# A change to a kernel

A Trainium2 kernel in Tile. Each change is traced through the code before it is run; then its result is given, and at the end why.

## The inputs

From the reference program:

~~~python
D_MODEL = 1024
BATCH = 1
SEQ = 512
DEPTH = 2
GRID_W = 64
CTX_LEN = 256
A_GROUPS = 4
A_GROUP_DIM = 128
A_WIDTH = A_GROUPS * A_GROUP_DIM
B_WIDTH = 512
CONV_WIDTH = 31
CONV_PAD = (CONV_WIDTH - 1) // 2
AB_IN = A_WIDTH + 2 * B_WIDTH
AB_MIX = A_WIDTH + B_WIDTH
C_HEADS = 4
C_KV_HEADS = 2
C_GROUP = C_HEADS // C_KV_HEADS
C_HEAD_DIM = 128
C_WIDTH = C_HEADS * C_HEAD_DIM
C_KV_WIDTH = C_KV_HEADS * C_HEAD_DIM
D_HEADS = 4
D_NOPE = 128
D_ROPE = 64
D_V = 128
Q_LORA = 384
KV_LORA = 256
D_WIDTH = D_HEADS * D_V
CD_IN = C_WIDTH + 2 * C_KV_WIDTH + Q_LORA + KV_LORA + D_ROPE
CD_SPLITS = [C_WIDTH, C_WIDTH + C_KV_WIDTH, C_WIDTH + 2 * C_KV_WIDTH,
             C_WIDTH + 2 * C_KV_WIDTH + Q_LORA, C_WIDTH + 2 * C_KV_WIDTH + Q_LORA + KV_LORA]
CD_MIX = C_WIDTH + D_WIDTH
Q_BLOCK = 128
ROPE_THETA = 10000.0
N_GROUPS = 4
EXPERTS_PER_GROUP = 8
N_EXPERTS = N_GROUPS * EXPERTS_PER_GROUP
TOP_K = 2
EXPERT_FF = 512
EXPERT_BLOCK = 128
N_MOD = 6
RMS_EPS = 1e-6
~~~

The reference program's inputs, by name, type and shape:

~~~text
x: float32 [1, 512, 1024]
c: float32 [1, 1024]
ctx: float32 [1, 256, 1024]
c_ctx: float32 [1024]
mod_w: float32 [2, 1024, 6144]
mod_b: float32 [2, 6144]
norm_mix_g: float32 [2, 1024]
norm_ffn_g: float32 [2, 1024]
w_in_ab: float32 [1, 1024, 1536]
conv_w: float32 [1, 31, 512]
conv_b: float32 [1, 512]
conv_norm_g: float32 [1, 512]
w_out_ab: float32 [1, 1024, 1024]
w_in_cd: float32 [1, 1024, 1728]
q_norm_g: float32 [1, 128]
k_norm_g: float32 [1, 128]
cq_norm_g: float32 [1, 384]
ckv_norm_g: float32 [1, 256]
w_uq: float32 [1, 384, 768]
w_ukv: float32 [1, 256, 1024]
w_out_cd: float32 [1, 1024, 1024]
router_grp_w: float32 [2, 1024, 4]
router_grp_b: float32 [2, 4]
router_exp_w: float32 [2, 1024, 32]
router_exp_b: float32 [2, 32]
exp_w_gate: float32 [2, 32, 1024, 512]
exp_w_up: float32 [2, 32, 1024, 512]
exp_w_down: float32 [2, 32, 512, 1024]
final_norm_g: float32 [1024]
~~~

## The kernel

This version passes the check below. Parts that the changes do not touch are left out, as marked.

~~~python
import math
from contextlib import ExitStack
import concourse.bass as bass
import concourse.tile as tile
from concourse import mybir
F32 = mybir.dt.float32
F32R = mybir.dt.float32r
BF = mybir.dt.bfloat16
I32 = mybir.dt.int32
AF = mybir.ActivationFunctionType
ALU = mybir.AluOpType
AX = mybir.AxisListType
PSUM = bass.MemoryType.PSUM
P = 128
D = 1024
KD = D // P
NX = 512
NC_ = 256
NT = NX + NC_
EPS = 1e-6
FF = 512
NE = 32
SEG = ((0, NX), (NX, NC_))
# ... lines 24 to 27 left out
C_TOK = 57
C_G4 = 63
C_E8 = 67
C_ODD = 75
C_BLK = 83
C_TKL = 95
C_Q0 = 55
# ... lines 35 to 40 stand in the diff
    def __getattr__(self, name):
        f = getattr(self.eng, name)
        def run(*a, **k):
            i = f(*a, **k)
            self.tc.keep_in_program_order(i)
            return i
        return run
class Kern:
    def __init__(self, ctx, tc, A, out):
        self.ctx, self.tc, self.nc, self.A, self.out = ctx, tc, tc.nc, A, out
        self.n = 0
        self.dbg = None
        self.bg = []
        self.manual = False
        self.turn, self.whole, self.fixed = 7, True, False
    def nm(self, s):
        self.n += 1
        return f"{s}_{self.n}"
    def ps(self, hold=False):
        self.turn += not hold
        if self.whole and not hold and self.turn % 8 == 0:
            return self.bank()
        return self.psum.tile([P, 512], F32, name=self.nm("ps"), tag="ps")
    def bank(self):
        return self.psg.tile([P, 512], F32, name=self.nm("psg"), tag="psg")
    def split(self, pool, src, shape, tag, eng="v", lo_tag=None, dep=None):
        nc = self.nc
        hi = pool.tile(list(shape), F32R, name=self.nm("hi"), tag=tag)
        lo = pool.tile(list(shape), F32R, name=self.nm("lo"), tag=lo_tag or tag)
        i = nc.scalar.activation(hi, src, AF.Copy)
        if dep is not None:
            self.after(i, dep.ins.name)
        if eng == "v":
            nc.vector.tensor_tensor(lo, src, hi, op=ALU.subtract)
# ... lines 75 to 83 left out
    def mm3(self, outs, lhs, rhss, start, stop):
        T = Pinned(self.tc, self.nc.tensor) if self.fixed else self.nc.tensor
        lh, ll = lhs
        n = len(outs)
        for o, (rh, rl) in zip(outs, rhss):
            T.matmul(o, lh, rh, start=start, stop=False)
        for o, (rh, rl) in zip(outs, rhss):
            T.matmul(o, lh, rl, start=False, stop=False)
        for o, (rh, rl) in zip(outs, rhss):
            T.matmul(o, ll, rh, start=False, stop=stop)
    def setup(self):
        nc, tc, A = self.nc, self.tc, self.A
        E = self.ctx.enter_context
        self.const = E(tc.tile_pool(name="const", bufs=1))
        self.psum = E(tc.tile_pool(name="psum", bufs=7, space=PSUM))
        self.psg = E(tc.tile_pool(name="psg", bufs=1, space=PSUM))
        c = self.const
        self.cc = c.tile([P, KD, 2], F32, name="cc")
        nc.sync.dma_start(out=self.cc, in_=A["cc"])
        self.XT = []
        for k in range(KD):
            t = c.tile([P, NT], F32, name=f"xt{k}")
            self.XT.append(t)
        for k in range(KD):
            nc.sync.dma_start(out=self.XT[k], in_=A["xT"][k])
        self.cols = c.tile([P, NCOL], F32, name="cols")
        nc.sync.dma_start(out=self.cols, in_=A["cols"])
# ... lines 111 to 121 left out
        self.cst = c.tile([P, NCST], F32, name="cst")
        self.ident = self.cst[:, K_ID:K_ID + P]
# ... lines 124 to 126 left out
        dp = self.ctx.enter_context(tc.tile_pool(name="dram", bufs=1, space=bass.MemoryType.DRAM))
        self.h2d = [dp.tile([NT + 1, D], F32, name="h2d0"), dp.tile([NX + 1, D], F32, name="h2d1")]
        self.yd = [dp.tile([2 * NT, D], F32, name="yd0"), dp.tile([2 * NX, D], F32, name="yd1")]
# ... lines 130 to 133 left out
        for _ in self.mod_vec_g(*a):
# ... lines 135 to 138 left out
        held, po = [], None
# ... lines 140 to 154 left out
    def mod_mm(self, po, w, k, nt, pin=False):
# ... lines 156 to 163 left out
    def mod_fin(self, po, l, v, t0, nt, dep=None):
# ... lines 165 to 175 left out
        po = self.ps(True)
# ... lines 177 to 193 left out
    def rstd_g(self, pool, tag, src, segs, dim, more=0):
# ... lines 195 to 211 left out
        for _ in range(more):
# ... lines 213 to 229 left out
        for _ in range(n):
# ... lines 231 to 236 left out
    def norm_split(self, pool, tag, r, a, sh, segs, ks=range(KD), hp=None, htag=None):
        nc = self.nc
        n = segs[-1][0] + segs[-1][1]
        H, todo = [], []
        for k in [*ks, None]:
            if k is not None:
                t = pool.tile([P, n], F32, name=self.nm("nt"), tag=tag)
                hi = (hp or pool).tile([P, n], F32R, name=self.nm("hh"), tag=htag or tag)
# ... lines 245 to 252 left out
            if k is not None:
                todo = [(lo, t, slice(o, o + w), sh[:, k, v:v + 1], hi) for v, (o, w) in enumerate(segs)]
        return H
    def add_gated(self, m, ps, o, w, g, v):
        x = self.XT[m][:, o:o + w]
        self.nc.vector.scalar_tensor_tensor(x, ps[:, :w], g[:, m, v:v + 1], x, op0=ALU.mult, op1=ALU.add)
    def out_proj(self, *a):
        for _ in self.out_proj_g(*a):
# ... lines 261 to 278 left out
    def phase_a(self):
        nc, tc, A = self.nc, self.tc, self.A
        rt = ExitStack()
        rtp = rt.enter_context(tc.tile_pool(name="rtA", bufs=8, side="right"))
        stg = rt.enter_context(tc.tile_pool(name="stgA", bufs=4, side="right"))
        wsp = rt.enter_context(tc.tile_pool(name="wspA", bufs=6, side="right"))
        with ExitStack() as es:
            E = es.enter_context
# ... lines 287 to 293 left out
            H = []
# ... lines 295 to 382 left out
            pa = []
# ... lines 384 to 386 left out
                    x = act.tile([P, NT], F32, name=self.nm("pa"), tag="a3")
# ... lines 388 to 392 left out
            CX, CC = [], []
            for t in range(4):
                CX.append(rtp.tile([P, 516], F32, name=self.nm("tx"), tag="rt"))
                nc.sync.dma_start(out=CX[t], in_=A["dftx"][t])
            for t in range(2):
                CC.append(act.tile([P, 512], F32, name=self.nm("tc"), tag="a3"))
                nc.sync.dma_start(out=CC[t], in_=A["dftt"][t])
            Y, U = [], []
# ... lines 401 to 414 left out
            mid = [self.ps(True) for _ in range(2)]
            for po, ts, n, tab in ((mid[0], range(4), 258, CX), (mid[1], range(4, 6), 256, CC)):
                fourier([(po[32 * g:32 * g + 1], 0, g, slice(64, 65)) for g in range(4)], ts, n, tab)
            half = slice(0, 64), slice(64, P)
# ... lines 419 to 444 left out
            og = self.out_proj_g(stg, wsp, "w_out", range(4), Y, SEG, self.mod[0, 2], 0)
# ... lines 446 to 458 left out
            src = cv
# ... lines 460 to 494 left out
    def phase_c(self, pss):
        self.turn = 2
        nc, tc, A = self.nc, self.tc, self.A
        V, S, T = nc.vector, nc.scalar, nc.tensor
        rt = ExitStack()
        rtp = rt.enter_context(tc.tile_pool(name="rtC", bufs=8, side="right"))
        stg = rt.enter_context(tc.tile_pool(name="stgC", bufs=3, side="right"))
        wsp = rt.enter_context(tc.tile_pool(name="wspC", bufs=6, side="right"))
        with ExitStack() as es:
            E = es.enter_context
            pool = lambda n, b: E(tc.tile_pool(name=n, bufs=b, reuse_waits="tile"))
# ... lines 506 to 511 left out
                raw = stg.tile([P, n], F32, name=self.nm("wc"), tag="stg")
# ... lines 513 to 516 left out
            ahead = {i: wload("w_cd", i * D, (KD, P), self.squared) for i in order[:1]}
# ... lines 518 to 528 left out
            H = self.norm_split(a3, "a3", r, a1, self.mod[1, 0], SEG)
# ... lines 530 to 604 left out
            def trans_unit(u):
# ... lines 606 to 611 left out
                for b in range(2):
                    po = self.ps()
                    for j in range(3):
                        kt = 3 * b + j
# ... lines 616 to 620 left out
            def value_unit(u):
                hv, out, qh = u["half"], u["out"], u["qt"] // 2
                if qh == 0:
                    op, ot = u["pool"]
# ... lines 625 to 634 left out
            def units(q, k, vs, vc, scale, out, pool, **rope):
                us, half = [], None
                for qt in range(4):
                    if qt % 2 == 0:
                        half = {}
# ... lines 640 to 715 left out
            def mla_qr(hp):
# ... lines 717 to 720 left out
                for i in range(2):
                    own, other = slice(64 * i, 64 * i + 64), slice(64 - 64 * i, 128 - 64 * i)
# ... lines 723 to 781 left out
    def moe(self, l, segs, outp, rt, last=False):
        self.turn = 7 - l
        nc, tc, A = self.nc, self.tc, self.A
        V, S, T, G = nc.vector, nc.scalar, nc.tensor, nc.gpsimd
        n = segs[-1][0] + segs[-1][1]
        nt = n // P
        nv = len(segs)
        sh2, gate = self.mod[l, 3], self.mod[l, 5]
        h2d, yd = self.h2d[l], self.yd[l]
        vt = lambda t_: 0 if t_ < NX // P else 1
        with ExitStack() as es:
            E = es.enter_context
            ring = E(tc.tile_pool(name=f"ring{l}", bufs=7, reuse_waits="tile"))
            wp = E(tc.tile_pool(name=f"moep{l}", bufs=1, reuse_waits="tile"))
            shared = [None]
            def slot(w=4096, dt=F32):
                return ring.tile([P, w], dt, name=self.nm("ring"), tag="ring")
            def keep(shape, dt=F32, tag=None, bufs=1, q=0):
                nm = self.nm("mk")
                if tag is None:
                    return wp.tile([P] + list(shape), dt, name=nm, tag=nm)
                if shared[0] is not None:
                    if (tag, q) not in shared[0]:
                        shared[0][tag, q] = wk.tile([P] + list(shape), dt, name=nm, tag=tag, bufs=bufs)
                    return shared[0][tag, q]
                return wk.tile([P] + list(shape), dt, name=nm, tag=tag, bufs=bufs)
# ... lines 808 to 817 left out
            hs = slot()
            off = [0]
            sm = lambda *shape: carve(hs, off, *shape)
            a2 = self.mod_scale(l, 4, C_FFNG)
            zb = keep([256], BF)
            V.memset(zb, 0.0)
# ... lines 824 to 832 stand in the diff
            idb = self.ident[:, None, :].to_broadcast([P, KD, P])
            cb = sm(nv, 36)
            sm0 = off[0]
            ssum, sqb, qv = sm(n), sm(n), sm(nv, 36)
            rwa, rws = [], []
            for v in range(nv):
                rwa.append(sm(KD, 36))
            sm1 = off[0]
            for v in range(nv):
                rws.append(sm(KD, 36))
                V.tensor_tensor(rwa[v], rw, bck(a2[:, :, v], 36), op=ALU.mult)
                V.tensor_tensor(rws[v], rw, bck(sh2[:, :, v], 36), op=ALU.mult)
            da, dsh = [None] * nv, [None] * nv
            def diag(X, dst, col):
                X.tensor_tensor(dst, idb, bck(col, P), op=ALU.mult)
            def logit_shift():
                pcb = self.ps()
                for v in range(nv):
                    q = qv[:, v, :]
                    V.tensor_reduce(q, rws[v].rearrange("p k e -> p e k"), axis=AX.X, op=ALU.add)
                    V.tensor_tensor(q, q, rb, op=ALU.add)
                    T.matmul(pcb[:, 36 * v:36 * v + 36], self.ones, q, start=True, stop=True)
                V.tensor_copy(cb.rearrange("p v c -> p (v c)"), pcb[:, :36 * nv])
                off[0] = sm1
# ... lines 857 to 873 stand in the diff
                    next(lg_, None)
            pG = self.ps(True)
            T.matmul(pG[:, :37 * nt], zb[:, 0:P], zb[:, :37 * nt], start=True, stop=False)
            G3 = pG[:, :37 * nt].rearrange("p (t c) -> p t c", c=37)
            def stats(k):
                for t_ in range(nt):
                    T.matmul(G3[:, t_, 0:36], self.XT[k][:, P * t_:P * t_ + P], rwa[vt(t_)][:, k, :], start=False, stop=False)
                if k == 0:
                    S.activation(ssum, self.XT[k][:, :n], AF.Square)
# ... lines 883 to 887 left out
            for _ in outp():
                if m:
                    stats(m - 1)
                m += 1
                if m == 3:
                    load(6 if nv == 2 else 5)
                    logit_shift()
# ... lines 895 to 907 stand in the diff
                G.memset(xs, 0.0)
                G.memset(xg, 0.0)
            stats(KD - 1)
            if nv == 2:
                load(1)
            self.exp_set()
            shr = [keep([D], tag="xt", bufs=2) for _ in range(nv if nv == 2 else 0)]
            def shift_rows(v, hh):
                po = self.ps()
                T.matmul(po, self.ones, dsh[v][:, 4 * hh:4 * hh + 4, :].rearrange("p k c -> p (k c)"), start=True, stop=True)
# ... lines 918 to 924 stand in the diff
                    for q in range(4):
                        k = 4 * hh + q
                        if nv == 1:
                            T.transpose(po[:, P * q:P * q + P], self.XT[k][:, P * t_:P * t_ + P], self.ident)
                        else:
                            T.matmul(po[:, P * q:P * q + P], self.XT[k][:, P * t_:P * t_ + P], da[vt(t_)][:, k, :], start=True, stop=True)
                    pos_.append(po)
                tms[t_] = (tm, pos_, [])
            def evac(t_, hh, X):
                tm, pos_, done = tms[t_]
                cs_ = slice(512 * hh, 512 * hh + 512)
# ... lines 936 to 1002 left out
            og = sm(nt, 4)
# ... lines 1004 to 1025 left out
            RH = keep([2, nt, 192], BF)
# ... lines 1027 to 1076 left out
            for q in range(2):
                x = keep([nt, P], BF, tag="Sx", bufs=2)
                for t_ in range(nt):
                    V.tensor_scalar(x[:, t_, :], iota, pos[:, nt * q + t_:nt * q + t_ + 1], None, op0=ALU.is_equal)
                oh.append(x)
            V.tensor_tensor(rs, rk, ck, op=ALU.subtract)
            def placed(c):
                po = self.ps()
                for q in range(2):
                    for t_ in range(nt):
                        T.matmul(po[:, :c.stop - c.start], oh[q][:, t_, :], RH[:, q, t_, c], start=t_ == 0 and q == 0, stop=t_ == nt - 1 and q == 1)
                return po
# ... lines 1089 to 1102 stand in the diff
                eng[0] = nc.sync
            G.memset(RH[:, 0, :, 160:192], 0.0)
            G.tensor_scalar(RH[:, 1, :, 160:192], O[:, 1], float(n), None, op0=ALU.mult)
            ge = sm(nt, 4)
            V.tensor_tensor(ge, Gl, bc(gm, 4), op=ALU.subtract)
            S.activation(ge, ge, AF.Exp)
            ex = sm(nt)
            V.tensor_tensor(ex, m2, m1, op=ALU.subtract)
            S.activation(ex, ex, AF.Exp)
            gs = sm(nt)
# ... lines 1113 to 1126 left out
            pb = placed(slice(64, 192))
            tb = keep([32])
            V.tensor_reduce(tb, third(pb[:, 0:96]), axis=AX.X, op=ALU.add)
            def out_rows(dst, ids, choice):
                x = sm(ids.shape[-1])
                V.tensor_scalar(x, ids, 0.0, 8192.0, op0=ALU.is_lt, op1=ALU.mult)
                V.tensor_tensor(x, x, ids, op=ALU.add)
                V.tensor_tensor(dst, x, choice, op=ALU.add)
# ... lines 1135 to 1140 stand in the diff
                    pw = self.ps()
                    T.matmul(pw[:, :32], self.cst[:, K_PRM + P * q:K_PRM + P * q + P], tb, start=True, stop=True)
                    V.tensor_copy(wd[:, q], pw[:, :32])
            cnt = keep([32])
            V.tensor_copy(cnt, pc[:, :32])
            nbf = keep([4, 32])
            ov = keep([32])
            V.tensor_tensor(ov, cnt, capf, op=ALU.subtract)
            bm = keep([32, 12], tag="S")
            V.tensor_tensor(bm, ov[:, :, None].to_broadcast([P, 32, 12]), ccol(C_BLK, 12, 32), op=ALU.is_gt)
            V.tensor_reduce(nbf[:, 0], bm, axis=AX.X, op=ALU.add)
            V.tensor_tensor(nbf[:, 1], cnt, capf, op=ALU.min)
            V.tensor_scalar(nbf[:, 1], nbf[:, 1], 64.0, None, op0=ALU.is_gt)
            two = lambda q: nbf[:, q].rearrange("p (a b) -> p a b", b=2)
# ... lines 1155 to 1161 stand in the diff
            V, S, T, G = nc.vector, nc.scalar, Pinned(tc, nc.tensor), nc.gpsimd
            self.whole = False
            rsk = rs.rearrange("p (k t) -> p k t", k=2)
            def spill_ids(cur, c):
                pq = self.ps()
                for q in range(2):
                    d = rsk[:, q]
                    if cur is not None:
                        d = keep([nt], tag="rd")
                        V.tensor_scalar(d, rsk[:, q], cur, None, op0=ALU.subtract)
                    x = keep([nt, P], BF, tag="Sx", bufs=2)
                    V.tensor_tensor(x, self.cst[:, K_I64:K_I64 + P][:, None, :].to_broadcast([P, nt, P]), bc(d, P), op=ALU.is_equal)
                    for t_ in range(nt):
                        r_ = RH[:, q, t_, :][:, c]
                        T.matmul(pq[:, :r_.shape[-1]], x[:, t_, :], r_, start=q == 0 and t_ == 0, stop=q == 1 and t_ == nt - 1)
                return pq
            def spill_cols(f, i, pq, w):
                V.tensor_reduce(f[:, 0], pq[:, 0:2 * w].rearrange("p (h e) -> p e h", h=2), axis=AX.X, op=ALU.add)
                V.tensor_copy(i[:, 0], f[:, 0])
                V.tensor_scalar(f[:, 0], f[:, 0], -1.0, None, op0=ALU.add)
                V.tensor_reduce(f[:, 1], third(pq[:, 2 * w:5 * w]), axis=AX.X, op=ALU.add)
                V.tensor_scalar(f[:, 2], f[:, 0], 0.0, 8192.0, op0=ALU.is_lt, op1=ALU.mult)
                V.tensor_tensor(f[:, 2], f[:, 2], f[:, 0], op=ALU.add)
                V.tensor_tensor(i[:, 1], f[:, 2], pq[:, 5 * w:6 * w], op=ALU.add)
# ... lines 1186 to 1195 stand in the diff
                xt = keep([KD, np_], tag=tag, bufs=bufs)
                for hh in range(2):
                    po = self.ps()
                    for q in range(4):
                        k = 4 * hh + q
                        T.transpose(po[:, np_ * q:np_ * q + np_], src[rows, P * k:P * k + P], self.ident[rows, rows])
                    dst = xt[:, 4 * hh:4 * hh + 4, :]
                    sv = po[:, :4 * np_].rearrange("p (q c) -> p q c", q=4)
                    if nv == 1:
                        for q in range(4):
                            k = 4 * hh + q
                            if hh:
                                V.tensor_scalar(xt[:, k, :], po[:, np_ * q:np_ * q + np_], a2[:, k, 0:1], sh2[:, k, 0:1], op0=ALU.mult, op1=ALU.add)
                            else:
                                S.activation(xt[:, k, :], po[:, np_ * q:np_ * q + np_], AF.Identity, bias=sh2[:, k, 0:1], scale=a2[:, k, 0:1])
                    elif hh:
                        V.tensor_copy(dst, sv)
# ... lines 1213 to 1248 stand in the diff
                    d, p = dst[64 * i:64 * i + 64, 512 * dh:512 * dh + 512], pd[64 * dh:64 * dh + 64, :]
                    if add:
                        V.tensor_tensor(d, p, d, op=ALU.add)
                    else:
                        S.activation(d, p, AF.Copy)
            def combine(ms, yh, yl, sel):
                for m in ms:
                    pss = [self.ps() for _ in segs]
                    for z, y in enumerate((yh, yl)):
                        for p, (o, w) in zip(pss, segs):
                            T.matmul(p[:, :w], y(m), sel(m)[:, o:o + w], start=z == 0, stop=z == 1)
                    for v, (p, (o, w)) in enumerate(zip(pss, segs)):
                        self.add_gated(m, p, o, w, gate, v)
            def spill_gather(e, ids):
                G.indirect_dma_start(
                    out=xs[half(e % 2)], out_offset=None, in_=h2d,
                    in_offset=bass.IndirectOffsetOnAxis(ap=ids[0:64], axis=0),
                    bounds_check=n, oob_is_err=False)
            def spill_sel(so, h, idc):
                V.tensor_scalar(so[h], self.cst[h, K_IOTA:K_IOTA + n], idc[h], None, op0=ALU.is_equal)
# ... lines 1269 to 1275 stand in the diff
                    S.activation(ys[half(e % 2), cs_], p, AF.Copy)
                scatter(ys[half(e % 2)], rows[0:64])
            def spill_split(e, parts, yh, yl):
                for cs_, p in parts:
                    S.activation(yh[half(e % 2), cs_], p, AF.Copy)
                for cs_, p in parts:
                    V.tensor_tensor(yl[half(e % 2), cs_], p, yh[half(e % 2), cs_], op=ALU.subtract)
            def clear(i, *ts):
                for t in ts:
                    G.memset(t[half(i)].bitcast(F32), 0.0)
            def spill_combine(h, so, yh, yl):
                combine(range(KD), lambda m: yh[h, P * m:P * m + P], lambda m: yl[h, P * m:P * m + P], lambda m: so[h, :])
            def scatter(y, rows):
                G.indirect_dma_start(
                    out=yd, out_offset=bass.IndirectOffsetOnAxis(ap=rows, axis=0), in_=y, in_offset=None,
                    bounds_check=2 * n - 1, oob_is_err=False)
            def spill_rest(e, W, blocks, ys, direct):
# ... lines 1293 to 1295 left out
                with tc.For_i(0, blocks, 1):
                    V.tensor_scalar(cur, cur, 64.0, None, op0=ALU.add)
                    pq = spill_ids(cur, slice(e, 192, 32))
                    io, ii = keep([3, 1], tag="rio"), keep([2, 1], I32, tag="rii")
                    spill_cols(io, ii, pq, 1)
                    spill_gather(e, ii[:, 0])
                    if not direct:
                        spill_sel(so, half(e % 2), io[:, 0])
                    parts = spill_block(W, e, io[:, 1])
                    if direct:
                        spill_store(e, parts, ys[0], ii[:, 1])
# ... lines 1307 to 1318 stand in the diff
                for p, (o, w) in zip(pss, segs):
                    T.matmul(p[:, :w], self.ones, self.eps.to_broadcast([P, w]), start=True, stop=False)
# ... lines 1321 to 1335 stand in the diff
                V.tensor_tensor(sqs[7], sqs[7], sqs[6], op=ALU.add)
                total(1)
                total(3)
                total(5)
                total(7, True)
                if not last:
                    po = self.ps(True)
                    for k in range(KD):
                        self.mod_mm(po, early[k], k, KD, pin=True)
                    self.held = po
                return pss
            def finish(r):
# ... lines 1348 to 1351 left out
                rb = self.rstd_fin(ring, "ring", r, segs, D)
                for m in range(KD):
                    o = res[m]
                    if m in (3, 6):
                        G.tensor_tensor(o, o, rb, op=ALU.mult)
                    else:
                        V.scalar_tensor_tensor(o, self.XT[m][:, :n], self.cols[:, C_FING + m:C_FING + m + 1], rb, op0=ALU.mult, op1=ALU.mult)
                    nc.sync.dma_start(out=self.out[m], in_=o)
            half = lambda i: slice(64 * i, 64 * i + 64)
# ... lines 1361 to 1377 stand in the diff
                        for i in range(2):
                            e = 2 * pr_ + i
                            spill_gather(e, si[:, 0, e:e + 1])
                            if not direct:
                                clear(i, *ys)
                                spill_sel(so, half(i), sf[:, 0, e:e + 1])
                        for i in range(2):
                            e = 2 * pr_ + i
                            with tc.If(rs_[i] > 0):
                                parts = spill_block(Ws[i], e, sf[:, 1, e:e + 1])
                                if direct:
                                    spill_store(e, parts, ys[0], si[:, 1, e:e + 1])
                                else:
                                    spill_split(e, parts, *ys)
                        if not direct:
                            spill_combine(slice(0, P), so, *ys)
                        for i in range(2):
# ... lines 1395 to 1466 stand in the diff
                finish(r)
            self.whole = True
            return r
def layout(i):
    import numpy as np
    f = lambda a: np.ascontiguousarray(np.asarray(a))
    kp = lambda w: np.asarray(w).reshape(KD, P, -1)
    A = {}
# ... lines 1475 to 1482 left out
    cols = np.zeros((P, NCOL), np.float32)
# ... lines 1484 to 1497 left out
    cst = np.zeros((P, NCST), np.float32)
# ... lines 1499 to 1512 left out
    W = np.asarray(i["w_in_cd"])[0]
# ... lines 1514 to 1547 left out
    gu = np.concatenate([g, u], 6)
    turn = np.arange(NE).reshape(4, 4, 2).transpose(1, 0, 2).reshape(NE)
# ... lines 1550 to 1584 left out
    A = {n: nc.dram_tensor(n, a.shape, mybir.dt.from_np(a.dtype), kind="ExternalInput").ap() for n, a in arrays.items()}
# ... lines 1586 to 1591 left out
~~~

## The check

Each version is built for the chip and then run in the instruction-level simulator with its race detector on. The run must end, and the outputs must be finite and agree with the reference within bounds. A version can fail by a data race, a semaphore race, a deadlock, NaN or inf, wrong values, a read of memory that it has not written, or a refusal by the build. The simulator fills memory that was never written with NaN and refuses most reads of bytes that still belong to an earlier tile. Tile gives a tile its slot at its first write; tiles of one tag take their slots in the order in which the code first writes them, while other ready work may be reordered; a deadlock over slots is found when the kernel is built. The race detector takes semaphore waits and drains, with what follows from them, as order. Queue order serves between TensorE's matmuls and transposes, except in the row-tile case below; on another engine it does not order a compute instruction's write after an earlier compute instruction's read, whatever the distance. It also counts as data races, when nothing orders them, two engines on one PSUM bank and 32-partition quadrant, reads included; two matmuls from different row tiles of one tiling mode into one bank and quadrant; and two Pool instructions in which different Q7 cores both read or both write the same 16 partitions, the cores being counted from each operand's start partition. A wait on an engine's compute instruction covers its earlier compute instructions. Most reads of SBUF or PSUM bytes last written under another tensor's name are refused, padding included.

## Change 1, to the kernel above

~~~diff
--- before.py
+++ after.py
@@ -35,6 +35,7 @@
 NCOL = 101
 K_ID, K_IOTA, K_TRI, K_PRM, K_I64 = 0, 128, 896, 1024, 1280
 NCST = 1408
+ORDER = (0, 2, 1, 3, 4, 6, 5, 8, 7, 9, 12, 13, 10, 11, 14, 15)
 class Pinned:
     def __init__(self, tc, eng):
         self.tc, self.eng = tc, eng
@@ -824,9 +825,6 @@
             iota = keep([P], BF)
             V.tensor_copy(iota, self.cst[:, K_IOTA:K_IOTA + P])
             nc.sync.dma_start(out=h2d[0:1, :].rearrange("o (p c) -> (o p) c", c=P), in_=zb[0:8].bitcast(F32))
-            for a in range(2 * nt):
-                nc.sync.dma_start(out=yd[P * a:P * a + P, :].rearrange("p (b c) -> p b c", c=P),
-                                  in_=zb.bitcast(F32)[:, None, :].to_broadcast([P, KD, P]))
             rw, rb = sm(KD, 36), sm(36)
             nc.sync.dma_start(out=hs[:, 0:36 * (KD + 1)], in_=A["rw"][l])
             bck = lambda ap, w: ap[:, :, None].to_broadcast([P, KD, w])
@@ -857,17 +855,21 @@
                 if nv == 2:
                     da[0] = sm(KD, P)
                     diag(G, da[0], a2[:, :, 0])
-            lq, spare = [], []
+            lq, spare, taken = [], [], []
             eng = [nc.sync]
             pin = tc.keep_in_program_order
             def load_parts():
-                for e in range(0, NE, 2):
-                    for src in (A["gu"][l, e, 0], A["gu"][l, e, 1], A["gu"][l, e + 1, 0], A["gu"][l, e + 1, 1], A["dn"][l, e], A["dn"][l, e + 1]):
-                        a = slot() if len(lq) % 8 != 6 else spare[0].tile([P, 4096], F32, name=self.nm("ring"), tag="ring")
-                        for c in ((slice(0, 2048), slice(2048, 4096)) if len(lq) >= 3 * NE - 3 else (slice(0, 4096),)):
-                            pin(eng[0].dma_start(out=a[:, c], in_=src[:, c]))
-                        lq.append(a)
-                        yield
+                gu = lambda p, i, h: A["gu"][l, 2 * ORDER[p] + i, h]
+                dn = lambda p, i: A["dn"][l, 2 * ORDER[p] + i]
+                todo = [gu(0, 0, 0)]
+                for p in range(16):
+                    todo += [gu(p, 0, 1), gu(p, 1, 0), dn(p, 0), gu(p, 1, 1), dn(p, 1)] + ([gu(p + 1, 0, 0)] if p < 15 else [])
+                for src in todo:
+                    a = slot() if len(lq) % 8 != 6 or taken else spare[0].tile([P, 4096], F32, name=self.nm("ring"), tag="ring")
+                    for c in ((slice(0, 2048), slice(2048, 4096)) if len(lq) >= 3 * NE - 3 else (slice(0, 4096),)):
+                        pin(eng[0].dma_start(out=a[:, c], in_=src[:, c]))
+                    lq.append(a)
+                    yield
             lg_ = load_parts()
             def load(k):
                 for _ in range(k):
@@ -895,13 +897,13 @@
             rt.close()
             spare.append(E(tc.tile_pool(name=f"ringx{l}", bufs=1, reuse_waits="tile")))
             wk = E(tc.tile_pool(name=f"moew{l}", bufs=1, reuse_waits="tile"))
-            xg = wk.tile([P, D], F32, name="xg", tag="xg")
+            xg = wk.tile([P, D], F32, name="xg")
             xs = wk.tile([P, D], F32, name="xs")
-            hb = wk.tile([P, D], F32, name="hb")
+            hb = wk.tile([P, 2, 2, P], F32, name="hb")
             k3 = lambda t: t.rearrange("p (k c) -> p k c", k=KD)
             V, S, T, G = (Pinned(tc, e) for e in (nc.vector, nc.scalar, nc.tensor, nc.gpsimd))
             if nv == 2:
-                da[1], dsh[0], dsh[1] = (k3(t) for t in (xg, xs, hb))
+                da[1], dsh[0], dsh[1] = (k3(t) for t in (xg, xs, keep([D], tag="y3", bufs=3)))
                 for t, c in ((dsh[0], sh2[:, :, 0]), (dsh[1], sh2[:, :, 1]), (da[1], a2[:, :, 1])):
                     diag(G, t, c)
             else:
@@ -918,7 +920,7 @@
                 return lambda: S.activation(shr[v][:, 512 * hh:512 * hh + 512], po, AF.Copy)
             tms = {}
             def token_major(t_):
-                tm = hb if t_ % 3 == 2 else keep([D], tag="y3", bufs=2)
+                tm = keep([D], tag="y3", bufs=3)
                 pos_ = []
                 for hh in range(2):
                     po = self.ps()
@@ -1089,14 +1091,16 @@
             pb = placed(slice(0, 64))
             idf, idi = keep([16]), keep([16], I32)
             V.tensor_reduce(idf, pb[:, 0:64].rearrange("p (h a b) -> p a h b", h=2, b=2), axis=AX.XY, op=ALU.add)
-            V.tensor_copy(idi, idf)
+            pad = sm(16)
+            V.tensor_scalar(pad, idf, 0.5, 8192.0, op0=ALU.is_lt, op1=ALU.mult)
+            V.tensor_tensor(idi, pad, idf, op=ALU.add)
             V.tensor_scalar(idf, idf, -1.0, None, op0=ALU.add)
             def gather(pr_):
                 return G.indirect_dma_start(
                     out=xg, out_offset=None, in_=h2d,
                     in_offset=bass.IndirectOffsetOnAxis(ap=idi[:, pr_:pr_ + 1], axis=0),
                     bounds_check=n, oob_is_err=False)
-            gather(0)
+            gather(ORDER[0])
             if nv == 1:
                 eng[0] = G
                 load(2)
@@ -1135,6 +1139,13 @@
             chc, yrow = keep([16]), keep([16], I32)
             V.tensor_reduce(chc, pb[:, 96:128].rearrange("p (a b) -> p a b", b=2), axis=AX.X, op=ALU.add)
             out_rows(yrow, idf, chc)
+            back, bf = keep([2, nt], I32), [sm(nt), sm(nt)]
+            V.tensor_tensor(bf[0], og[:, :, 0], og[:, :, 1], op=ALU.add)
+            V.tensor_scalar(bf[0], bf[0], -8192.0, 8191.0, op0=ALU.mult, op1=ALU.add)
+            V.tensor_tensor(bf[1], self.cols[:, C_TOK:C_TOK + nt], self.cols[:, C_TKL:C_TKL + nt], op=ALU.add)
+            V.tensor_tensor(bf[0], bf[0], bf[1], op=ALU.add)
+            V.tensor_copy(back[:, 0], bf[0])
+            V.tensor_scalar(back[:, 1], bf[0], float(n), None, op0=ALU.add)
             wd = keep([2, 32])
             def slot_weights():
                 for q in range(2):
@@ -1155,7 +1166,8 @@
             V.tensor_reduce(nbf[:, 3, 0:16], two(0), axis=AX.X, op=ALU.add)
             V.tensor_reduce(nbf[:, 2, 0:16], two(1), axis=AX.X, op=ALU.add)
             V.tensor_tensor(nbf[:, 2, 0:16], nbf[:, 2, 0:16], nbf[:, 3, 0:16], op=ALU.add)
-            V.tensor_copy(nbf[:, 2:4, 16:32], nbf[:, 2:4, 0:16])
+            for p, r_ in enumerate(ORDER):
+                G.tensor_copy(nbf[0:1, 2:4, 16 + p:17 + p], nbf[0:1, 2:4, r_:r_ + 1])
             nbi = keep([4, 32], I32)
             V.tensor_copy(nbi, nbf)
             G.memset(hs[:, 0:1], 0.0)
@@ -1186,10 +1198,9 @@
             sf, si = keep([3, 32]), keep([2, 32], I32)
             def spill_table():
                 spill_cols(sf, si, spill_ids(None, slice(0, 192)), 32)
-            def weights(e):
-                b, i = 6 * (e // 2), e % 2
-                return ([g.rearrange("p (k c f) -> p k c f", k=4, c=2) for g in lq[b + 2 * i:b + 2 * i + 2]],
-                        lq[b + 4 + i].rearrange("p (k d) -> p k d", k=4))
+            def weights(p):
+                return [(lambda h, i=i: lq[6 * p + 2 * i + h].rearrange("p (k c f) -> p k c f", k=4, c=2),
+                         lambda i=i: lq[6 * p + 3 + 2 * i].rearrange("p (k d) -> p k d", k=4)) for i in range(2)]
             spills = []
             def xpose(src, rows, tag, bufs):
                 np_ = rows.stop - rows.start
@@ -1213,36 +1224,32 @@
                     else:
                         S.activation(dst, sv, AF.Copy)
                 return xt
-            def gate_up(W, xt, s, wcol, mid=None, bank=None, tag=""):
-                po = (bank or self.ps)()
-                for k in range(KD):
-                    if mid and k == KD // 2:
-                        mid()
+            def gate_up(po, W, xt, s, ks):
+                for k in ks:
                     for c in range(2):
-                        T.matmul(po[64 * c:64 * c + 64, :], xt[:, k, s], W[0][k // 4][:, k % 4, c, :], start=k == 0, stop=k == KD - 1)
-                sg = keep([256], tag="sg")
-                S.activation(sg, po[:, :256], AF.Silu)
-                h = [hb[:, P * b:P * b + P] for b in ((6, 7) if tag else (0, 1))]
+                        T.matmul(po[64 * c:64 * c + 64, :], xt[:, k, s], W[0](k // 4)[:, k % 4, c, :], start=k == 0, stop=k == KD - 1)
+            def gated(po, wcol):
+                h = hb[:, 0]
+                S.activation(h.rearrange("p b c -> p (b c)"), po[:, :256], AF.Silu)
                 for b in range(2):
-                    cs_ = slice(P * b, P * b + P)
-                    V.scalar_tensor_tensor(h[b], sg[:, cs_], wcol, po[:, 256 + P * b:384 + P * b], op0=ALU.mult, op1=ALU.mult)
+                    V.scalar_tensor_tensor(h[:, b], h[:, b], wcol, po[:, 256 + P * b:384 + P * b], op0=ALU.mult, op1=ALU.mult)
                 return h
-            def turned(h, tag=""):
-                ht = []
+            def turned(h):
                 for b in range(2):
                     po = self.ps()
-                    T.transpose(po[:, :P], h[b], self.ident)
-                    ht.append(keep([P], tag=f"ot{b}") if tag == "o" else hb[:, P * (2 + 2 * int(tag) + b):P * (3 + 2 * int(tag) + b)])
-                    S.activation(ht[b], po[:, :P], AF.Copy)
-                return ht
-            def down(W, ht, mid=None):
+                    T.transpose(po[:, :P], h[:, b], self.ident)
+                    S.activation(hb[:, 1, b], po[:, :P], AF.Copy)
+                return [hb[:, 1, b] for b in range(2)]
+            def extra(W, xt, s, wcol):
+                po = self.ps()
+                gate_up(po, W, xt, s, range(KD))
+                return down(W, turned(gated(po, wcol)))
+            def down(W, ht):
                 pd = self.ps()
                 for j, kt in enumerate((0, 2, 1, 3)):
-                    if mid and j == 2:
-                        mid()
                     for dh in range(2):
                         T.matmul(pd[64 * dh:64 * dh + 64, :], ht[kt % 2][:, 64 * (kt // 2):64 * (kt // 2) + 64],
-                                 W[1][:, kt, 512 * dh:512 * dh + 512], start=j == 0, stop=j == 3)
+                                 W[1]()[:, kt, 512 * dh:512 * dh + 512], start=j == 0, stop=j == 3)
                 return pd
             def place(dst, i, pd, add=True):
                 for dh in range(2):
@@ -1269,7 +1276,7 @@
             def spill_block(W, e, wc):
                 i = e % 2
                 xt = xpose(xs, half(i), "xto", 1)
-                pd = down(W, turned(gate_up(W, xt, slice(0, 64), wc, tag="o"), "o"))
+                pd = extra(W, xt, slice(0, 64), wc)
                 return [(slice(512 * dh, 512 * dh + 512), pd[64 * dh:64 * dh + 64, :]) for dh in range(2)]
             def spill_store(e, parts, ys, rows):
                 for cs_, p in parts:
@@ -1307,12 +1314,6 @@
                     else:
                         spill_split(e, parts, *ys)
                         spill_combine(half(e % 2), so, *ys)
-            def fetched(m):
-                pss_ = [self.ps() for _ in segs]
-                for t_ in range(nt):
-                    o = P * t_ - segs[vt(t_)][0]
-                    T.matmul(pss_[vt(t_)][:, o:o + P], fy[t_][:, P * m:P * m + P], self.ident, start=o == 0, stop=False)
-                return pss_
             def token_rstd():
                 sqs = [t[:, n * q:n * q + n] for t in (slot(), slot()) for q in range(4)]
                 pss = [self.bank()] + [self.ps(True) for _ in segs[1:]]
@@ -1321,15 +1322,8 @@
                 def total(k, stop=False):
                     for p, (o, w) in zip(pss, segs):
                         T.matmul(p[:, :w], self.ones, sqs[k][:, o:o + w], start=False, stop=stop)
-                yh, yl, sel = pend
-                ahead = fetched(0)
                 for m in range(KD):
-                    pss_, ahead = ahead, fetched(m + 1) if m + 1 < KD else None
-                    for z, y in enumerate((yh, yl)):
-                        for p, (o, w) in zip(pss_, segs):
-                            T.matmul(p[:, :w], y(m), sel(m)[:, o:o + w], start=False, stop=z == 1)
-                    for v, (p, (o, w)) in enumerate(zip(pss_, segs)):
-                        self.add_gated(m, p, o, w, gate, v)
+                    combine([m], *pend)
                     self.squared = S.activation(sqs[m], self.XT[m][:, :n], AF.Square)
                     if m in (1, 3, 5):
                         G.tensor_tensor(sqs[m], sqs[m], sqs[m - 1], op=ALU.add)
@@ -1361,17 +1355,16 @@
             def value(q, e, hi):
                 kw = dict(min_val=0, max_val=hi) if hi else {}
                 return nc.values_load(nbi[0:1, q, e:e + 1], **kw)
-            def overflow(pr_, Ws, xt, y, ys, direct):
+            def overflow(pos_, pr_, Ws, xt, y, ys, direct):
                 shared[0] = {}
-                if pr_ % 8 == 0:
-                    spills[:] = nc.values_load_multi_w_load_instructions(nbi[0:1, 2, pr_:pr_ + 8])[1]
-                with tc.If(spills[pr_ % 8] > 0, label=f"ov{l}_{pr_}"):
+                if pos_ % 8 == 0:
+                    spills[:] = nc.values_load_multi_w_load_instructions(nbi[0:1, 2, 16 + pos_:24 + pos_])[1]
+                with tc.If(spills[pos_ % 8] > 0, label=f"ov{l}_{pr_}"):
                     tc.mark_branch_hint_location(f"sp{l}_{pr_}", "LikelyTaken", [mybir.EngineType.PE])
                     for i in range(2):
                         e = 2 * pr_ + i
                         with tc.If(value(1, e, None) > 0):
-                            h = gate_up(Ws[i], xt, half(1 - i), wd[:, 1 - i, e:e + 1], tag="o")
-                            place(y, 1 - i, down(Ws[i], turned(h, "o")), False)
+                            place(y, 1 - i, extra(Ws[i], xt, half(1 - i), wd[:, 1 - i, e:e + 1]), i == 1)
                     with tc.If(value(3, pr_, None) > 0, label=f"sp{l}_{pr_}"):
                         rs_ = [value(0, 2 * pr_ + i, 12) for i in range(2)]
                         so = None if direct else keep([n], F32R, tag="S")
@@ -1395,72 +1388,105 @@
                             with tc.If(rs_[i] > 1):
                                 spill_rest(2 * pr_ + i, Ws[i], rs_[i] - 1, ys, direct)
                 shared[0] = None
-            xts = {0: xpose(xg, slice(0, P), "xt", 2)}
-            gather(1)
+            def read_back(t_):
+                v = stage[0][:, 2048 * (t_ % 2):2048 * (t_ % 2) + 2048].rearrange("p (q c) -> p q c", q=2)
+                for q in range(2):
+                    G.memset(v[:, q], 0.0)
+                    G.indirect_dma_start(
+                        out=v[:, q], out_offset=None, in_=yd,
+                        in_offset=bass.IndirectOffsetOnAxis(ap=back[:, q, t_:t_ + 1], axis=0),
+                        bounds_check=2 * n - 1, oob_is_err=False)
+            def merge(t_):
+                v = stage[0][:, 2048 * (t_ % 2):2048 * (t_ % 2) + 2048].rearrange("p (q c) -> p q c", q=2)
+                V.tensor_tensor(v[:, 0], v[:, 0], v[:, 1], op=ALU.add)
+                for hh in range(2):
+                    po = self.ps()
+                    for q in range(4):
+                        T.transpose(po[:, P * q:P * q + P], v[:, 0, P * (4 * hh + q):P * (4 * hh + q) + P], self.ident)
+                    for q in range(4):
+                        k = 4 * hh + q
+                        x = self.XT[k][:, P * t_:P * t_ + P]
+                        V.scalar_tensor_tensor(x, po[:, P * q:P * q + P], gate[:, k, vt(t_):vt(t_) + 1], x, op0=ALU.mult, op1=ALU.add)
+                if t_ + 2 < nt:
+                    read_back(t_ + 2)
+            mc = lambda m: slice(P * m, P * m + P)
+            xt = xpose(xg, slice(0, P), "xt", 2)
+            gather(ORDER[1])
             load(1)
-            fy = []
-            def fetch_rows(j):
-                a = slot()
-                v = a.rearrange("p (t q c) -> p t q c", t=2, q=2)
-                for t_ in range(2):
+            pend, stage = None, []
+            other = self.ps(True)
+            pa = self.bank()
+            gate_up(pa, weights(0)[0], xt, half(0), range(4))
+            slot_weights()
+            for p, r_ in enumerate(ORDER):
+                direct = r_ % 4 < 2
+                y = keep([D], tag="y3", bufs=3)
+                ys = [xs] if direct else [keep([D], F32R, tag="y3", bufs=3) for _ in range(2)]
+                G.memset(y[64:128], 0.0)
+                W = weights(p)
+                tc.mark_branch_hint_location(f"ov{l}_{r_}", "LikelyTaken", [mybir.EngineType.PE])
+                if p == 12:
+                    stage.append(spare[0].tile([P, 4096], F32, name=self.nm("ring"), tag="ring"))
+                    for t_ in range(2):
+                        read_back(t_)
+                gate_up(pa, W[0], xt, half(0), range(4, KD))
+                h = gated(pa, wd[:, 0, 2 * r_:2 * r_ + 1])
+                if p > 12 and 2 * (p - 13) < nt:
+                    merge(2 * (p - 13))
+                gate_up(other, W[1], xt, half(1), range(2))
+                ht = turned(h)
+                if p == 0:
+                    spill_table()
+                if pend:
+                    combine(range(4), *pend)
+                gate_up(other, W[1], xt, half(1), range(2, 4))
+                if pend:
+                    combine(range(4, KD), *pend)
+                place(y, 0, down(W[0], ht), False)
+                overflow(p, r_, W, xt, y, ys, direct)
+                load(4)
+                if p == 15 and not last:
+                    early = []
                     for q in range(2):
-                        o = n * q + P * (2 * j + t_)
-                        pin(nc.sync.dma_start(out=v[:, t_, q], in_=yd[o:o + P, :]))
-                    V.tensor_tensor(v[:, t_, 0], v[:, t_, 0], v[:, t_, 1], op=ALU.add)
-                    fy.append(v[:, t_, 0])
-            for pr_ in range(16):
-                direct = pr_ < 15
-                y = keep([D], tag="y3", bufs=2)
-                ys = [xs] if direct else [keep([D], F32R, tag="y3", bufs=2), keep([D], F32R, tag="xg")]
-                G.memset(y, 0.0)
-                if pr_:
+                        a = slot()
+                        for j in range(2):
+                            pin(nc.sync.dma_start(out=a[:, 2048 * j:2048 * j + 2048].rearrange("p (k n) -> p k n", k=2), in_=A["modw"][1, 2, 2 * q + j]))
+                        early += [a[:, D * k:D * k + D] for k in range(4)]
+                gate_up(other, W[1], xt, half(1), range(4, 6))
+                own = xt
+                if p < 15:
+                    xt = xpose(xg, slice(0, P), "xt", 2)
+                    if p < 14:
+                        gather(ORDER[p + 2])
+                gate_up(other, W[1], own, half(1), range(6, KD))
+                if p == 11:
+                    taken.append(1)
+                else:
                     load(1)
-                W = [weights(2 * pr_ + i) for i in range(2)]
-                wcol = lambda i: wd[:, i, 2 * pr_ + i:2 * pr_ + i + 1]
-                ht = [None] * 2
-                def turn(i, h, also=None):
-                    def run():
-                        ht[i] = turned(h, str(i))
-                        if also:
-                            also()
-                    return run
-                h = gate_up(W[0], xts[pr_], half(0), wcol(0), None if pr_ else slot_weights, self.bank)
-                tc.mark_branch_hint_location(f"ov{l}_{pr_}", "LikelyTaken", [mybir.EngineType.PE])
-                h = gate_up(W[1], xts[pr_], half(1), wcol(1), turn(0, h, None if pr_ else spill_table))
-                if not direct:
-                    for j in range(2):
-                        fetch_rows(j)
-                overflow(pr_, W, xts[pr_], y, ys, direct)
-                load(4)
-                if not direct:
-                    if nt > 4:
-                        fetch_rows(2)
-                    if not last:
-                        early = []
-                        for q in range(2):
-                            a = slot()
-                            for j in range(2):
-                                pin(nc.sync.dma_start(out=a[:, 2048 * j:2048 * j + 2048].rearrange("p (k n) -> p k n", k=2), in_=A["modw"][1, 2, 2 * q + j]))
-                            early += [a[:, D * k:D * k + D] for k in range(4)]
-                pd = down(W[0], ht[0], turn(1, h))
+                h = gated(other, wd[:, 1, 2 * r_ + 1:2 * r_ + 2])
+                if p > 12 and 2 * (p - 13) + 1 < nt:
+                    merge(2 * (p - 13) + 1)
+                if p < 15:
+                    pa = self.bank()
+                    nw = weights(p + 1)[0]
+                    gate_up(pa, nw, xt, half(0), range(2))
+                ht = turned(h)
+                if p < 15:
+                    gate_up(pa, nw, xt, half(0), range(2, 4))
+                place(y, 1, down(W[1], ht))
                 load(1)
-                if pr_ + 1 < 16:
-                    xts[pr_ + 1] = xpose(xg, slice(0, P), "xt", 2)
-                    if pr_ + 2 < 16:
-                        gather(pr_ + 2)
-                place(y, 0, pd)
-                place(y, 1, down(W[1], ht[1]))
                 if direct:
-                    scatter(y, yrow[:, pr_:pr_ + 1])
-            yh, yl = ys
-            for q in range(2):
-                cs_ = slice(512 * q, 512 * q + 512)
-                S.activation(yh[:, cs_], y[:, cs_], AF.Copy)
-                V.tensor_tensor(yl[:, cs_], y[:, cs_], yh[:, cs_], op=ALU.subtract)
-            sel = keep([n], F32R, tag="S")
-            V.tensor_scalar(sel, self.cst[:, K_IOTA:K_IOTA + n], idf[:, 15:16], None, op0=ALU.is_equal)
-            mc = lambda m: slice(P * m, P * m + P)
-            pend = (lambda m: yh[:, mc(m)], lambda m: yl[:, mc(m)], lambda m: sel)
+                    scatter(y, yrow[:, r_:r_ + 1])
+                    pend = None
+                    continue
+                yh, yl = ys
+                for q in range(2):
+                    cs_ = slice(512 * q, 512 * q + 512)
+                    S.activation(yh[:, cs_], y[:, cs_], AF.Copy)
+                    V.tensor_tensor(yl[:, cs_], y[:, cs_], yh[:, cs_], op=ALU.subtract)
+                sel = keep([n], F32R, tag="S")
+                V.tensor_scalar(sel, self.cst[:, K_IOTA:K_IOTA + n], idf[:, r_:r_ + 1], None, op0=ALU.is_equal)
+                pend = ((lambda m, a=yh: a[:, mc(m)]), (lambda m, a=yl: a[:, mc(m)]), (lambda m, a=sel: a))
             self.exp_set()
             r = token_rstd()
             if last:
~~~

### Trace

1. Hunks in order.
 - `ORDER` permutes 16 pair numbers.
 - The zeroing DMAs of `yd` go.
 - `load_parts` takes a new part order. `taken` stops use of the spare slot.
 - `hb` becomes `[P,2,2,P]`. Tag "y3" gets three buffers. `dsh[1]` and `tm` move to "y3".
 - `idi` gets 8192 for padding.
 - `back` and `bf` are new.
 - `nbf[.., 16:32]` is now filled by 16 Pool copies on partition 0.
 - `weights`, `gate_up`, `gated`, `turned`, `extra` and `down` are rewritten.
 - `fetched` goes, and `token_rstd` calls `combine`.
 - `overflow` takes a position.
 - `read_back` and `merge` are new, and the main loop is rebuilt.

2. `yd` without zeroing. Can unwritten rows be read? `turn` reshapes the experts to (4,4,2) and transposes, so pair `r` holds group `r % 4`, and `direct = r_ % 4 < 2` means groups 0 and 1. The direct pairs 0, 1, 4, 5, 8, 9, 12, 13 sit at positions 0, 2, 4, 6, 7, 9, 10, 11, and `read_back` starts at `p == 12`, after all of them. For a token outside groups 0 and 1, `bf[0]` gets at least 8191, above `2 * n - 1`, and `G.memset(v[:, q], 0.0)` supplies its zeros. The filling of `og` and of the token columns is left out, so their values stay unjudged.

3. Padding in `idi`. Index 8192 exceeds `bounds_check=n`, so those rows of `xg` keep old content. For `nv == 2` the first content is the `da[1]` diagonal over all of `xg`; for `nv == 1` it is `G.memset(xg, 0.0)`. Both are finite, and no one-hot row feeds an empty slot's weight. `pad` and `idi` read `idf` before the subtraction of 1, in traced order. No unwritten read here.

4. Tag "y3", three buffers. A non-direct trip first writes `y`, then `yh` and `yl` in `overflow`. The previous `yh` and `yl` are last read by the two `combine` calls, which stand before `overflow`. Position 12 after 11, and 13 after 12, both fit: the new `y` takes the slot of a tile already read or the oldest one. Tag "S" follows the same pattern (`sel` is read by `combine`, then `so`, then the new `sel`). No circular wait appears.

5. PSUM. `other` is held through the loop and `pa` is the one `psg` bank. The next `self.bank()` comes after `gated(pa, ...)` has read the old one. Each `gate_up` splits its output into partitions 0-63 and 64-127, separate quadrants, and only the matmuls of `k == 0` have `start`. The Trainium skill's PSUM page gives bits per bank and quadrant, so the two halves do not clear each other. Bank and quadrant sharing closes there.

6. `nbf`, traced from `nbf = keep([4, 32])`, that is `[128, 4, 32]`. Every line from there to `V.tensor_copy(nbi, nbf)` is printed. The writers are:
 - `nbf[:, 0]`: 128 partitions, columns 0-31.
 - `nbf[:, 1]`: 128 partitions, columns 0-31.
 - `nbf[:, 3, 0:16]` and `nbf[:, 2, 0:16]`: 128 partitions, columns 0-15.
 - New: `G.tensor_copy(nbf[0:1, 2:4, 16 + p:17 + p], nbf[0:1, 2:4, r_:r_ + 1])`, partition 0 only, for p = 0 (column 16), p = 8 (column 24) and p = 15 (column 31).

 The removed line was `V.tensor_copy(nbf[:, 2:4, 16:32], nbf[:, 2:4, 0:16])`, on all partitions. Partitions 1 to 127 of rows 2 and 3, columns 16 to 31, therefore have no writer: 127 × 32 elements.

7. Is the hole read? `nbi = keep([4, 32], I32)` is followed by `V.tensor_copy(nbi, nbf)`, with no partition slice. It reads all 128 partitions and all 128 elements of each. `keep` without a tag gives `nbf` its own tag in `wp`, so no earlier tile of that name filled it. The bytes hold either NaN from never being written or the data of another tensor of an earlier phase. That only partition 0 of `nbi` is used (`nbi[0:1, ...]`) does not narrow the read. It runs in every call of `moe`, before any expert block.

8. Pool neighbours: all sixteen copies start at partition 0, so one core serves them. Their outputs are disjoint and their inputs lie in columns 0-15. No core conflict.

9. Part order against `weights`. `todo` yields for each p: index 6p = gu(0,0), 6p+1 = gu(0,1), 6p+2 = gu(1,0), 6p+3 = dn(0), 6p+4 = gu(1,1), 6p+5 = dn(1). `weights` reads `lq[6 * p + 2 * i + h]`. For i = 1, h = 1 that is 6p+3, which is dn(0), not gu(1,1). `lq[6 * p + 3 + 2 * i]` also names 6p+3 for dn of i = 0. At p = 0 expert 1's contraction steps 4-7 use `lq[3]`, and `lq[4]` is never read. The shapes agree (4096 columns), so nothing refuses it; the odd experts get finite wrong values.

10. Does that stop the ring? Eight parts are loaded before the loop by the printed calls, then six a trip. `load(4)` at trip p, up to p = 11, loads as far as index 6p+11, while the later `gate_up(other, W[1], ..., range(4, 6))` still reads the slot of 6p+3. A DMA onto that slot waits for that matmul, and the matmul needs nothing later, so no cycle follows. At p = 11 the last load is skipped, and index 78 is taken from the ring by `taken`. The spare's last tile, index 70, belongs to p = 11, before `stage` is written.

11. Weighing. The full-width copy of `nbf` is certain on every schedule and precedes all expert work. The misindexed weight would give wrong values later, at the comparison. No build cycle was found in the printed lines. The forecast is a refused read of unwritten bytes at `V.tensor_copy(nbi, nbf)`.

Verdict before the run: it reads memory that it has not written, or goes out of bounds (chance of passing: 3 in 100).

### Result

The version deadlocked.

~~~text
DeadlockException: Deadlock detected!
Tile ring_483_3462 (needed by I-3463, InstDMACopy from kernel.py::870) is waiting for a slot of tag 'ring' of pool 'ring0' (bufs=7); all of that tag's slots are held by ring_335_2319, ring_336_2321, ring_337_2323, ring_338_2325, ring_340_2329, ring_418_2904, ring_482_3460.
Tile ps_430_3016 (needed by I-3006, BassTileConditionalBlock from kernel.py::1362) is waiting for a slot of tag 'ps' of pool 'psum' (bufs=7); only 1 of that tag's slots is held (by ps_419_2906), but this control-flow block can't start until as many are free as its body uses.
If the tiles on a line above must be live at the same time, raise bufs= for their tag or give some of them another tag.
  line 1613, in kernel: with tile.TileContext(nc) as tc, ExitStack() as ctx:
~~~

## Trying a fix

The message has two lines. Its second is the root: the block at line 1362, the outer `tc.If` of `overflow`, needs slots of tag "ps" (`bufs=7`) while `ps_419_2906` holds one. That tile is `other = self.ps(True)`, likely the only long holder; its accumulation starts before `overflow` and ends after it. Six slots stay free, so the body likely uses seven. The first line follows: `load(4)` put `ring_482` in, and `ring_483` waits for weights that the blocked body reads. A repair can keep all seven "ps" slots free at the block. The "psg" bank serves, because `gated(pa, ...)` ends `pa` before `other` starts, and `gated(other, ...)` ends `other` before the next `pa`. The deadlock hid two slips from steps 6, 7 and 9: unwritten `nbf` on partitions 1 to 127, and the index for i = 1, h = 1.

~~~diff
--- before.py
+++ after.py
@@ -1168,5 +1168,5 @@
             V.tensor_tensor(nbf[:, 2, 0:16], nbf[:, 2, 0:16], nbf[:, 3, 0:16], op=ALU.add)
             for p, r_ in enumerate(ORDER):
-                G.tensor_copy(nbf[0:1, 2:4, 16 + p:17 + p], nbf[0:1, 2:4, r_:r_ + 1])
+                G.tensor_copy(nbf[:, 2:4, 16 + p:17 + p], nbf[:, 2:4, r_:r_ + 1])
             nbi = keep([4, 32], I32)
             V.tensor_copy(nbi, nbf)
@@ -1200,5 +1200,5 @@
                 spill_cols(sf, si, spill_ids(None, slice(0, 192)), 32)
             def weights(p):
-                return [(lambda h, i=i: lq[6 * p + 2 * i + h].rearrange("p (k c f) -> p k c f", k=4, c=2),
+                return [(lambda h, i=i: lq[6 * p + 2 * i + h + i * h].rearrange("p (k c f) -> p k c f", k=4, c=2),
                          lambda i=i: lq[6 * p + 3 + 2 * i].rearrange("p (k d) -> p k d", k=4)) for i in range(2)]
             spills = []
@@ -1415,5 +1415,4 @@
             load(1)
             pend, stage = None, []
-            other = self.ps(True)
             pa = self.bank()
             gate_up(pa, weights(0)[0], xt, half(0), range(4))
@@ -1434,4 +1433,5 @@
                 if p > 12 and 2 * (p - 13) < nt:
                     merge(2 * (p - 13))
+                other = self.bank()
                 gate_up(other, W[1], xt, half(1), range(2))
                 ht = turned(h)
~~~

`pa` and `other` now alternate on the one "psg" bank, and the body of `overflow` takes no tile from it, so its seven "ps" slots can be free. The copies fill all of `nbf` from one start partition. With the index mended, parts 6p to 6p+3 are finished before `load(4)`. What remains is risk in Pool accesses that start at partition 64, in the left-out columns behind `back`, and in later slots; a pass is more likely than not. Chance of passing: 66 in 100.

The patched version passed the check.

The run confirms that the three mends pass together, on no chip; neither the `nbf` copy nor the `lq` index was tested alone. The patch cures the deadlock. It gives up an overlap: with one "psg" buffer, each `gate_up` bank waits until `gated` has read the last. Seven free slots is one way to serve the block; it needs only as many as its body uses. Splitting the eight banks six and two, with `other` in the pool of two, might serve as well.

## Why change 1 failed

For a tag whose tiles in the body hold no slot yet, as "ps" here, a control-flow block starts only when as many slots are free as its body uses; the message gives this rule. Each `extra` makes four "ps" tiles: one of its own, two in `turned`, one in `down`. The two calls in `overflow` make eight, so the body can use all seven slots, and `other`, which the pinned matmuls behind the block still write, can never be freed for it. Before the change, both `gate_up` results were consumed before `overflow`.

On a chip. The build stops while the instructions are being ordered, so no program exists and nothing reaches a chip.

The trace in hindsight. Step 5 went wrong. It wrote "`other` is held through the loop" but then tested only banks, quadrants and written-bits; it assumed that a held tile costs one slot and nothing else. Placing `overflow` between `gate_up(other, W[1], xt, half(1), range(2, 4))` and `range(4, 6)`, and counting four "ps" tiles per `extra`, would have shown a block that can want more than the six free slots.

Step 10 is also false: the matmul that it calls free of later needs stands behind the block. It treated only plain instructions as readers of the ring, though `overflow` reads both experts' weights. It also says that at p = 11 the last load is skipped; the code skips the `load(1)` before `gated(other, ...)`, and the trip's last `load(1)` still runs and takes index 78. Step 11's "No build cycle was found" rests on steps 5 and 10.

The partial `nbf` fill of steps 6 and 7 and the wrong `lq` index of step 9 are real in the printed lines, but were never run, since the build stopped first. The patched version has neither: it copies `nbf[:, 2:4, ...]` and indexes `2 * i + h + i * h`.

To carry over. When a PSUM tile is changed to live across a Tile `If` block, count the tiles of its tag that the block's body makes. A body never uses more than `bufs` slots of a tag; check that the slots left free meet what it uses. Treat the block as a reader of every weight tile its body names.
